# A change to a kernel

A Trainium2 kernel in raw Bass. Each change is traced through the code before it is run; then its result is given, and at the end why.

## The inputs

From the reference program:

~~~python
D_MODEL = 1024
BATCH = 1
SEQ = 256
DEPTH = 2
PLE_DIM = 256
GRID_W = 64
NA_HEADS = 8
NA_HEAD_DIM = 64
NA_ROWS = 8
NA_COLS = 16
NA_BAND = 2 * NA_COLS
NA_NCB = GRID_W // NA_COLS
NA_WIDTH = NA_HEADS * NA_HEAD_DIM
MLA_HEADS = 8
MLA_NOPE = 64
MLA_ROPE = 32
MLA_V = 64
MLA_Q_LORA = 768
MLA_KV_LORA = 256
MLA_WIDTH = MLA_HEADS * MLA_V
ROPE_THETA = 10000.0
Q_BLOCK = 128
N_IN = 3 * NA_WIDTH + MLA_Q_LORA + MLA_KV_LORA + MLA_ROPE + 2 * D_MODEL
D_FF = 2816
N_EXPERTS = 8
TOP_K = 2
D_FF_EXPERT = 3584
N_DENSE = (DEPTH + 1) // 2
N_MOE = DEPTH // 2
DEEPNORM_ALPHA = (2 * DEPTH) ** 0.25
DEEPNORM_BETA = (8 * DEPTH) ** -0.25
LN_EPS = 1e-5
RMS_EPS = 1e-6
MASK_VALUE = -1e30
DEPTH_2 = 1
HEAD_DIM = 64
N_HEADS_A = 4
N_HEADS_C = 4
N_HEADS_D = 4
CONV_CH = 4 * HEAD_DIM
CONV_K = 3
MIX_WIDTH = (N_HEADS_A + N_HEADS_C + N_HEADS_D) * HEAD_DIM + CONV_CH
N_GROUPS = MIX_WIDTH // HEAD_DIM
BLOCK = 128
CMP_LEN = 32
CMP_STRIDE = 16
CMP_HIDDEN = 256
SEL_BLOCK = 64
N_SELECT = 16
def setup_inputs(seed=0):
    out = dict(first_inputs(seed))
    for name, value in second_inputs(seed + 1).items():
        if name != "x":
            out[name + "_2"] = value
    return out
def setup_inputs(seed=0):
    import zlib
    import numpy as np
    out = dict(_drawn_inputs(seed))
    spreads = {}
    factors = {'b_gate': 8.0,
     'q_norm_g': 8.0,
     'w_uq': 2.714,
     'kv_norm_g': 8.0,
     'na_rpb': 8.0,
     'moe_b_router': 3.648,
     'b_gate_2': 8.0,
     'g_q_nsa_2': 8.0,
     'g_k_cmp_2': 8.0,
     'g_k_slc_2': 8.0,
     'g_k_win_2': 8.0,
     'pe_k_cmp_2': 7.783,
     'g_q_dil_2': 8.0,
     'g_k_dil_2': 8.0,
     'g_out_2': 3.729,
     'g_ffn_2': 4.663}
    for name, (base, spread) in spreads.items():
        noise = np.random.default_rng([zlib.crc32(name.encode()), seed]).standard_normal(out[name].shape)
        drawn = base * np.exp(spread * noise) if base else spread * noise
        out[name] = jnp.asarray(drawn.astype(out[name].dtype))
    for name, factor in factors.items():
        out[name] = (out[name] * factor).astype(out[name].dtype)
    return out
~~~

## The kernel

This version passes the check below. Parts that the changes do not touch are left out, as marked.

~~~python
from contextlib import ExitStack
import numpy as np
import concourse.bass as bass
from concourse import mybir
from concourse.alu_op_type import AluOpType as ALU
F32 = mybir.dt.float32
F32R = mybir.dt.float32r
I32 = mybir.dt.int32
U32 = mybir.dt.uint32
ACT = mybir.ActivationFunctionType
AX_X = mybir.AxisListType.X
P = 128
SEQ = 256
QT = SEQ // P
D = 1024
DT = D // P
# ... lines 17 to 21 left out
NA_H, GRID_W, NA_COLS, NA_DR, NA_DC = 8, 64, 16, 15, 31
# ... lines 23 to 40 left out
BIAS_ROWS = 6
# ... lines 42 to 67 left out
CAP = P
PASSES = -(-SEQ // CAP)
# ... lines 70 to 95 left out
def moe_unit_of(kind, g, c):
    return 2 * MOE_ORDER.index((kind, g)) + c
def turned_in(g):
    return moe_unit_of("w1", 1, 1) if g == 0 else moe_unit_of("w2", g - 1, int(g < GROUPS_E - 1))
ROWS_FETCHED = (9, 21)
# ... lines 101 to 107 stand in the diff
           "one": 1, "ln_eps": 1, "rms_eps": 1, "q_scale": A_H}
SEEN = [P * (i + 1) for i in range(QT)]
CONST2_W = {"dist": QT * SEQ, "dist_dil": QT * SEQ, "times_dil": QT * SEQ, "past": sum(SEEN),
            "dist_cmp": QT * N_CMP, "vis_cmp": QT * N_CMP}
def offsets(widths):
    out, at = {}, 0
# ... lines 114 to 124 left out
def shape_constants():
# ... lines 126 to 138 left out
    turn = np.zeros((ROPE, ROPE))
# ... lines 140 to 147 left out
    put("first_row", np.tile(np.arange(8) * PASSES * CAP, QT)[None])
    put("iota", np.arange(CAP)[None])
# ... lines 150 to 176 left out
def build(nc, t):
    with ExitStack() as ctx:
        base_of = {}
        def sb(name, shape, dt=F32):
            base_of[name] = -(-nc.sbuf_base // 32) * 32
            return ctx.enter_context(nc.sbuf_tensor(name, shape, dt))
        def parts(name, of, shape, first=0):
            return nc.alloc_sbuf_tensor_at(name, shape, F32R, offset=base_of[of] + 4 * first)
        def sem(name):
            return ctx.enter_context(nc.semaphore(name))
# ... lines 187 to 191 left out
        arena_mla = sb("arena_mla", [P, 4096])
        arena_o = sb("arena_o", [P, 2048])
        arena_bias = sb("arena_bias", [P, NA_H * BIAS_ROWS * GRID_W])
# ... lines 195 to 217 left out
        ring_lo = [parts(f"weights_rest{i}", "weight_ring", [P, SLOT], SLOT * i) for i in range(SLOTS)]
        q_na, k_na, v_na, v_mla = [tiles(a, n) for a, n in zip(cut(arena_gate, [1024] * 4), (4, 4, QT, QT))]
        ple_gates = [tiles(arena_mla[:, 2048 * l:2048 * (l + 1)], QT) for l in range(LAYERS)]
# ... lines 221 to 225 left out
        merged_parts = [parts("merged_short", "arena_mla", [P, DT, SEQ]), parts("merged_rest", "arena_mla", [P, DT, SEQ], 2048)]
        gates = [work, z]
        q_nope, q_rope, k_nope, k_rope = cut(arena_mla, [NOPE_TILES * SEQ, ROPE_TILES * SEQ, NOPE_TILES * SEQ, SEQ])
        q_nope, q_rope, k_nope = tiles(q_nope, NOPE_TILES), tiles(q_rope, ROPE_TILES), tiles(k_nope, NOPE_TILES)
        o_na, o_mla = [tiles(a, 4) for a in cut(arena_o, [1024, 1024])]
        na_bias = arena_bias[:, :].rearrange("p (h j c) -> p h j c", h=NA_H, j=BIAS_ROWS)
        lat, merged = work, work
        k_unturned = z[:, 0, :]
        in_x = [parts(name, "weight_ring", [P, DT, SEQ], SLOT * RING + 2048 * i) for i, name in enumerate(("layer_in_short", "layer_in_rest"))]
        lat_x = [parts("latents_short", "arena_o", [P, DT, SEQ]), parts("latents_rest", "probs", [P, DT, SEQ])]
        o_x = [parts("heads_short", "probs", [P, 4, SEQ]), parts("heads_rest", "probs", [P, 4, SEQ], 4 * SEQ)]
        in_w = [parts(f"layer_weights_short{b}", "weight_ring", [P, 2048], SLOT * (RING + 1) + 2048 * b) for b in range(2)]
        ff_silu = arena_mla[:, 2048:3072].rearrange("p (b s) -> p b s", b=2)
        assert base_of["arena_o"] == base_of["work"] + 5 * 4 * DT * SEQ
        ff_x_both = parts("ffn_in_both", "work", [P, 6, DT * SEQ])[:, 0:6:5, :]
        ff_up = std[:, :, :].rearrange("p t s -> p (t s)")
        ff_x = [tiles(ff_x_both[:, i, :], DT) for i in range(2)]
        ff_h = [parts("ffn_hidden_short", "arena_mla", [P, 4, 2, SEQ]), parts("ffn_hidden_rest", "probs", [P, 4, 2, SEQ])]
        assert base_of["probsT"] == base_of["probs"] + 4 * QT * 2 * SEQ
        ff_w = [parts(f"ffn_weights_short{b}", "arena_gate", [P, 2048], 2048 * (1 - b)) for b in range(2)]
        x_tok = arena_bias[:, 0:2048].rearrange("p (t d) -> p t d", t=QT)
        GROUP_W = 4 * CAP
        x_hi = parts("tokens_short", "arena_mla", [P, DT, CAP])
        x_lo = parts("tokens_rest", "arena_mla", [P, DT, CAP], DT * CAP)
        h_hi = parts("hidden_short", "arena_gate", [P, 2, 4, CAP])
        h_lo = parts("hidden_rest", "arena_gate", [P, 2, 4, CAP], 2 * GROUP_W)
        moe_h = arena_o[:, 0:GROUP_W]
        x_rows = arena_o[:, 512:512 + D]
        first_rows = arena_mla[:, 0:D]
        moe_y = arena_bias[:, 2048:2048 + D]
        shorts = [parts(f"expert_short{i}", of, [P, 2048], first) for i, (of, first) in enumerate(
            (("residual", 0), ("arena_gate", 2048), ("work", 0), ("arena_bias", 0), ("probs", 0), ("arena_mla", 2048)))]
        side_rows = nc.alloc_sbuf_tensor_at("side_rows", [P, D], F32, offset=base_of["std"])
# ... lines 259 to 265 stand in the diff
        rows_in = nc.dram_tensor("expert_rows_in", (EXPERTS * ROWS_E, D), F32, kind="Internal").ap()
        rows_out = nc.dram_tensor("expert_rows_out", (EXPERTS * ROWS_E, D), F32, kind="Internal").ap()
        pos, sel = [a.rearrange("p (t e) -> p t e", t=QT) for a in cut(arena_bias[:, 2048:2048 + 2 * QT * EXPERTS], [QT * EXPERTS] * 2)]
        const2 = {n: arena_bias[:, a:b] for n, (a, b) in CONST2_AT.items()}
        for n in ("dist", "dist_dil", "times_dil", "dist_cmp", "vis_cmp"):
# ... lines 271 to 274 left out
        qkd, qc, kc, vc, vd, cvb, cvc = cut(arena_mla, [1024, 512, 512, 512, 512, 512, 512])
        qkd = tiles(qkd, 4)
        qc, kc, vc, vd, cvb, cvc = [tiles(a, 2) for a in (qc, kc, vc, vd, cvb, cvc)]
        gu, vsw, win_k, win_v, hid, gate_l, gate_s, k_cmp, v_cmp, conv = cut(
            arena_o, [2 * (SEQ + 2), QT * VSW, 16 * N_CMP, 16 * N_CMP, 4 * N_CMP, 24, 24, N_CMP, HD, 512])
# ... lines 280 to 294 left out
        mix_x = [[parts(f"group{g}_short", "arena_mla", [P, 2, SEQ], at), parts(f"group{g}_rest", "arena_mla", [P, 2, SEQ], at + 512)]
# ... lines 296 to 308 left out
        dve_ps = [ctx.enter_context(nc.psum_tensor(f"dve_ps{i}", [P, 512], F32)) for i in range(2)]
        job_ps = [ctx.enter_context(nc.psum_tensor(f"job_ps{i}", [P, 512], F32)) for i in range(4)]
        score_ps, turn_ps, out_ps = job_ps[0:2], job_ps[2], job_ps[3]
        layer_turn_ps = [(turn_ps, dve_ps[l % 2]) for l in range(LAYERS)]
        acc_ps = job_ps
        mix_ps = dve_ps + score_ps
        def acc(j):
            return acc_ps[j // 2][:, (j % 2) * SEQ:(j % 2 + 1) * SEQ]
# ... lines 317 to 353 left out
        x_rows_here, x_rows_turned = sem("x_rows_here"), sem("x_rows_turned")
        first_rows_here = sem("first_rows_here")
        y_stored, y_picked, y_summed = sem("y_stored"), sem("y_picked"), sem("y_summed")
        put_picked, put_turned, put_ready = sem("put_picked"), sem("put_turned"), sem("put_ready")
# ... lines 358 to 364 stand in the diff
        moe_w_short, moe_dve_rest = sem("moe_w_short"), sem("moe_dve_rest")
        moe_unit_done, moe_silu_done, moe_h_full = sem("moe_unit_done"), sem("moe_silu_done"), sem("moe_h_full")
        moe_h_turned, moe_h_short, moe_h_done = sem("moe_h_turned"), sem("moe_h_short"), sem("moe_h_done")
        moe_y_copied, z_summed = sem("moe_y_copied"), sem("z_summed")
# ... lines 369 to 410 left out
        def ple_block(l):
            def dmas(slot):
                return [(tiles(slot[:, 0:2 * D], 2), panel(t["w_ple"][l], 0, D)),
                        (tiles(slot[:, 2 * D:2 * D + 2 * SEQ], 2),
# ... lines 415 to 432 left out
        def layer_plan(l):
            w = t["w_in"][l]
            out = [(two_panels(w, COL_LAT + c0) if l and c0 == 512 else halves(panel(w, COL_LAT + c0, COL_LAT + c1)),
                    "D" * ((c1 - c0) // P)) for c0, c1 in lat_blocks(l)]
            out += [(two_panels(w, COL_Q), "AAAA"), (two_panels(w, COL_K), "DDDD"), (None, "AA"),
                    (halves(panel(w, COL_ROPE, COL_ROPE + P)), "D"), (two_panels(w, COL_V), "AA"),
                    (uq_panels(t["w_uq"][l]), "AAAA"), (halves(panel(t["w_uq"][l], 512, 768)), "AA"),
                    (halves(panel(t["w_ukv"][l], 0, 1024)), "D" * NOPE_TILES + "DAA"), (None, "D")]
            out += [(two_panels(w, COL_GATE + 512 * i), "AAAA") for i in range(4)]
            out += [(halves(panel(t["w_na_o"][l], 0, D)), "D" * DT), (halves(panel(t["w_mla_o"][l], 0, D)), "D" * DT)]
            out += [(halves(panel(t["w_out"][l], 512 * i, 512 * (i + 1))), "UU") for i in range(2)]
            out += [(ple_block(l), "AAAA")]
            if l:
                out += [(None, "D" + "A" * 4)]
# ... lines 447 to 461 left out
        plan += [(None, "D")]
# ... lines 463 to 475 left out
        for at, (dmas, what) in enumerate(plan):
# ... lines 477 to 481 left out
            if dmas:
                blocks.append((dmas, {"A": (act_tile_ready, n.a), "D": (dve_tile_ready, n.d),
# ... lines 484 to 630 left out
        def _(pool):
            def load_bias(l):
                pool.dma_start(arena_bias[:, :], t["na_rpb"][l]).then_inc(bias_loaded, 16)
# ... lines 634 to 643 left out
            for l in range(LAYERS):
# ... lines 645 to 649 left out
                for i in POOL_UNITS:
# ... lines 651 to 659 left out
                    nc.gpsimd.tensor_tensor(ring_lo[block % RING][:, half], ring[:, block % RING, half], ff_w[i % 2][:, :],
                                            ALU.subtract).then_inc(pool_w_split, 1)
# ... lines 662 to 685 left out
            pool.dma_start(first_rows[0:CAP, :], rows_in[0:CAP, :]).then_inc(first_rows_here, 16)
# ... lines 687 to 693 left out
            pool.dma_start(arena_bias[:, 0:CONST2_N], t["consts2"]).then_inc(const2_loaded, 16)
            pool.dma_start(arena_bias[:, CONST2_N:CONST2_N + 6 * HD], t["w2_cmp"]).then_inc(const2_loaded, 16)
            def swap(two, done):
                pool.dma_start(two[lower, 1, :], two[upper, 0, :]).then_inc(done, 16)
                pool.dma_start(two[upper, 1, :], two[lower, 0, :]).then_inc(done, 16)
# ... lines 699 to 722 left out
        def _(pe):
# ... lines 724 to 823 left out
                            m = nc.tensor.matmul(out_ps[j["at"], p % 2 * SEQ + skip:(p % 2 + 1) * SEQ], j["v"][i], probsT[0:ks, b, i, 0:SEQ - skip],
                                                 start=i == 0, stop=two[0]["causal"] or i == tiles_k - 1, skip_group_check=skip > 0)
# ... lines 826 to 862 left out
            def merged_rows(l, after):
                for u in range(4):
# ... lines 865 to 867 left out
                    for i in range(QT):
                        for k in range(4):
                            if u < 2 and i == 0:
                                pe.wait_ge(*after(4 * c + k))
                            for p, (a, w) in enumerate(((0, short), (1, short), (0, rest))):
                                m = nc.tensor.matmul(acc_ps[2 * i + u // 2][:, :], merged_parts[a][:, 4 * c + k, i * P:(i + 1) * P], w[:, k, :],
# ... lines 874 to 926 left out
            def swiglu(f_tiles, after):
                units = ffn_units(f_tiles, n)
                for u, (kind, block, c, pair, _) in enumerate(units):
# ... lines 930 to 932 left out
                    if kind == "w2":
                        pe.wait_ge(ffn_h_ready, n.pair + pair + 1)
                        short, rest = tiles(short, 2), tiles(rest, 2)
                        for b in range(4):
                            r, half = slice(b // 2 * P, (b // 2 + 1) * P), slice(b % 2 * 512, (b % 2 + 1) * 512)
                            for k in range(2):
                                for i, (w, h) in enumerate(((short, 0), (short, 1), (rest, 0))):
                                    m = nc.tensor.matmul(acc_ps[b][:, :], ff_h[h][:, pair % 4, k, r], w[:, k, half],
# ... lines 941 to 961 left out
            def experts(turn):
                base = EXPERTS * turn
                def tokens(it, rows=x_rows):
                    for k in range(DT):
                        m = nc.tensor.transpose(job_ps[k // 4][:, (k % 4) * CAP:(k % 4 + 1) * CAP],
                                                rows[0:CAP, k * P:(k + 1) * P], const("ident"))
                    m.then_inc(x_rows_turned, 1)
                def up(it, kind, g, c):
# ... lines 970 to 978 left out
                    for k in range(4):
                        for i, (a, w) in enumerate(((x_hi, short), (x_hi, rest), (x_lo, short))):
                            m = nc.tensor.matmul(bank[0:CAP, :], a[:, 4 * c + k, :], w[:, k, :], start=(c == k == i == 0),
                                                 stop=(c == 1 and k == 3 and i == 2))
                    m.then_inc(moe_unit_done, 1)
                def turn_h(it, g):
                    pe.wait_ge(moe_h_full, it * GROUPS_E + (g + 1))
                    for j in range(4):
                        m = nc.tensor.transpose(job_ps[2 + g % 2][:, j * CAP:(j + 1) * CAP], moe_h[0:CAP, j * P:(j + 1) * P],
                                                const("ident"))
                    m.then_inc(moe_h_turned, 1)
                def down(it, g, c):
# ... lines 991 to 998 left out
                    for k in range(2):
                        for i, (h, w) in enumerate(((h_hi, short), (h_hi, rest), (h_lo, short))):
                            for n_half in range(2):
                                m = nc.tensor.matmul(dve_ps[n_half][0:CAP, :], h[:, g % 2, 2 * c + k, :],
# ... lines 1003 to 1021 left out
                def last_beside(u):
                    if u == PUT_TURNED:
                        pe.wait_ge(put_picked, turn + 1)
                        for i in range(QT):
                            m = nc.tensor.transpose(job_ps[0][0:CAP, i * P:(i + 1) * P], pick_row[:, i, :], const("ident"))
# ... lines 1027 to 1036 left out
                with pe.Fori(0, EXPERTS - 1) as e:
                    it = e + base
                    one(it)
                    pe.wait_ge(x_rows_here, 16 * (it + 1))
                    tokens(it + 1)
                    for c in range(2):
# ... lines 1043 to 1057 stand in the diff
                    done = 0
                    for c in range(2):
                        u = moe_unit_of("w2", g, c)
                        slot, half = unit_half(u)
                        if columns == 0:
                            pe.wait_ge(*rest_ready(u, it))
                        short, rest = tiles(shorts[u % SHORTS][:, :], 2), tiles(ring_lo[slot][:, half], 2)
                        for k in range(2):
# ... lines 1066 to 1072 stand in the diff
                        if columns == 1:
# ... lines 1074 to 1080 stand in the diff
                if k == DT // 2:
                    pe.wait_ge(weights_here[0], 32)
                return x_here[k // (DT // 2)], 16
            for l in range(LAYERS):
                xs = k_tiles(x)
                for i, (c0, c1) in enumerate(lat_blocks(l)):
                    if l == 0 or i == 0:
                        feature_tiles("D", weights(DT, c1 - c0, landed=l + i > 0), xs,
# ... lines 1089 to 1140 left out
                nc.tensor.matmul(dve_bank()[:, :], const("turn"), q_rope, start=True, stop=True).then_inc(dve_tile_ready, 1)
                for i in range(QT):
                    bank = act_bank()
                    for k in range(KVLT):
                        for p, (a, part) in enumerate(((w[0], 0), (w[0], 1), (w[1], 0))):
                            m = nc.tensor.matmul(bank[:, :], lat_x[part][:, QLT + k, i * P:(i + 1) * P], a[:, k, D // 2:D],
                                                 start=(k == p == 0), stop=(k == KVLT - 1 and p == 2))
                    m.then_inc(act_tile_ready, 1)
                nc.tensor.matmul(dve_bank()[:, 0:SEQ], const("turn"), k_unturned, start=True, stop=True)\
# ... lines 1150 to 1154 left out
                def beside_pair(p):
# ... lines 1156 to 1160 left out
                    else:
                        heads_w.append(weights(4, D))
# ... lines 1163 to 1166 left out
                assert layer_turn_ps[l][1] is dve_ps[(n.d + 1) % 2]
# ... lines 1168 to 1184 left out
                w_ple = weights(2, D)
                p_l = tiles(ring[:, i % RING, 2 * D:2 * D + 2 * SEQ], 2)
# ... lines 1187 to 1193 left out
                turn_rows(2 * l, dve_ps + job_ps[0:2])
                embedding(2, 4)
                if l == 0:
# ... lines 1197 to 1200 left out
                    turn_rows(2 * l + 1, act_ps + job_ps[0:2])
                else:
# ... lines 1203 to 1212 left out
                        nc.tensor.matmul(bank[:, 0:8], const("before"), sel[:, 0, 0:EXPERTS], start=True, stop=True)
# ... lines 1214 to 1223 left out
                    turn_rows(2 * l + 1, dve_ps + job_ps[0:2])
# ... lines 1225 to 1349 left out
            def split_mix(group, js, u):
# ... lines 1351 to 1355 left out
                for j in js:
                    for i in range(2):
                        for p, (w, part) in enumerate(((short, 0), (short, 1), (rest, 0))):
                            m = nc.tensor.matmul(mix_ps[j // 2][:, j % 2 * SEQ:(j % 2 + 1) * SEQ],
                                                 w[:, 2 * group + i - 4 * c, j % 4 * P:(j % 4 + 1) * P], mix_x[group][part][:, i, :],
# ... lines 1361 to 1414 left out
        def _(act):
# ... lines 1416 to 1424 left out
            def square(out, src, done, width=None):
                nc.scalar.activation(out, src, ACT.Square).then_inc(done, 1)
            def logs_and_exps():
                nc.scalar.preload_act_table_set("natural_log_exp_and_others")
            def inverse_root_of_sum(two, scale, eps, done):
                read(two[:, 0, :], ACT.Ln, bias=const(eps), scale=scale)
                act.wait_ge(act_tile_done, n.a)
                nc.scalar.activation(two[:, 1, :], two[:, 0, :], ACT.Exp, scale=-0.5).then_inc(done, 1)
# ... lines 1433 to 1447 left out
            def attention(first, pairs, fill, between=None, turns=None):
# ... lines 1449 to 1460 left out
                def copy(a):
# ... lines 1462 to 1466 left out
                    nc.scalar.activation(probsT[0:ks, a % 2, :, :].rearrange("p t s -> p (t s)")[:, 0:width],
                                         (turns[a % 2] if turns else turn_ps)[0:ks, 0:width], ACT.Copy).then_inc(probsT_copied, 1)
# ... lines 1469 to 1481 left out
            def swiglu(units, clear=False):
                for kind, _, _, pair, _ in units:
# ... lines 1484 to 1489 left out
                    for f in (2 * pair, 2 * pair + 1) if clear and 2 * pair < EXPERTS * PASSES else ():
                        group = slice(f * CAP, (f + 1) * CAP)
                        act.dma_start(rows_in[group, :], clear_rows).then_inc(rows_cleared, 16)
                        act.dma_start(rows_out[group, :], clear_rows).then_inc(rows_cleared if f else y_stored, 16)
            def expert_short(it, u, free=True):
# ... lines 1495 to 1500 left out
                nc.scalar.activation(shorts[u % SHORTS][:, :], ring[:, slot, half], ACT.Copy).then_inc(moe_w_short, 1)
            def load_rows(e, turn):
                act.dma_start(x_rows[:, :], rows_in.rearrange("(n r) d -> n r d", r=CAP)[PASSES * e + turn]).then_inc(x_rows_here, 16)
            def tokens_short(q, half):
                act.wait_ge(x_rows_turned, q + 1)
                nc.scalar.activation(x_hi[:, 4 * half:4 * half + 4, :].rearrange("p k s -> p (k s)"),
                                     job_ps[half][:, 0:GROUP_W], ACT.Copy).then_inc(moe_x_short, 1)
            def experts(turn):
                base = EXPERTS * turn
                def silu(it, g):
                    act.wait_ge(moe_unit_done, it * UNITS + (moe_unit_of("w1", g, 1) + 1))
                    nc.scalar.activation(moe_h[0:CAP, :], act_ps[0][0:CAP, 0:GROUP_W], ACT.Silu).then_inc(moe_silu_done, 1)
                def h_short(it, g):
                    act.wait_ge(moe_h_turned, it * GROUPS_E + (g + 1))
                    nc.scalar.activation(h_hi[:, g % 2].rearrange("p f s -> p (f s)"), job_ps[2 + g % 2][:, 0:GROUP_W], ACT.Copy)\
                        .then_inc(moe_h_short, 1)
                def one(it, e, last):
                    nc.scalar.activation(silu_table[:, 0:1], const("one"), ACT.Silu)
                    for u in range(UNITS):
# ... lines 1520 to 1527 left out
                            for half in range(2):
                                tokens_short(it + 1, half)
                        if u == UNITS - 1 and last:
                            act.wait_ge(last_columns, turn + 1)
# ... lines 1532 to 1540 stand in the diff
                                                         ACT.Copy)
                            m.then_inc(moe_y_copied, 1)
                        ahead = u + SHORTS
                        if ahead < UNITS:
                            expert_short(it, ahead)
                        elif not last:
                            expert_short(it + 1, ahead - UNITS)
                    if not last:
                        act.wait_ge(moe_y_copied, it + (1 - turn))
                        act.dma_start(rows_out.rearrange("(n r) d -> n r d", r=CAP)[PASSES * e + turn], moe_y[0:CAP, :])\
# ... lines 1551 to 1560 left out
            def latent_short(l, i):
# ... lines 1562 to 1565 left out
                nc.scalar.activation(in_w[i % 2][:, :], ring[:, block % RING, c * 2048:(c + 1) * 2048], ACT.Copy)\
# ... lines 1567 to 1571 left out
            for l in range(LAYERS):
# ... lines 1573 to 1577 left out
                for j in range(4):
                    read(q_na[:, j, :], ACT.Copy, scale=HD ** -0.5)
# ... lines 1580 to 1583 left out
                def in_short(i):
# ... lines 1585 to 1588 left out
                    nc.scalar.activation(in_w[i % 2][:, 0:width], ring[:, block % RING, c * 2048:c * 2048 + width], ACT.Copy)\
                        .then_inc(lat_w_short, 1)
                in_short(6)
                for i in range(QT):
                    read(v_na[:, i, :], ACT.Copy, width=512)
                in_short(7)
                for i in range(ROPE_TILES):
                    read(q_rope[:, i, :], ACT.Copy, scale=MLA_QK ** -0.5)
                in_short(8)
                for j in range(NOPE_TILES):
                    read(q_nope[:, j, :], ACT.Copy, scale=MLA_QK ** -0.5)
                    if j % 2:
                        in_short(9 + j // 2)
                for i in range(QT):
                    read(v_mla[:, i, :], ACT.Copy, width=512)
                in_short(11)
                def gate_tiles(p):
                    for s in (2 * p, 2 * p + 1):
                        read(gates[s // DT][:, s % DT, :], ACT.Identity, bias=param("b_gate")[:, l * 16 + s:l * 16 + s + 1])
                        if p + 2 < layer_pairs:
# ... lines 1609 to 1612 left out
                            nc.scalar.activation(tiles(in_w[p % 2][:, :], DT)[:, :, at], tiles(ring[:, block % RING, half], DT)[:, :, at],
                                                 ACT.Copy).then_inc(gate_w_short, 1)
# ... lines 1615 to 1620 left out
                for c in range(2):
                    act.wait_ge(*in_units(l)[IN_UNITS - 2 + c][2])
                    nc.scalar.activation(in_w[c][:, :], ring[:, heads_block % RING, c * 2048:(c + 1) * 2048], ACT.Copy)\
                        .then_inc(heads_w_short, 1)
                nc.scalar.activation(alpha_ident, const("ident"), ACT.Copy, scale=ALPHA).then_inc(alpha_ready, 1)
                units = layer_units(l)
                def short_w(i):
                    block, c, _ = units[i]
                    act.wait_ge(*weights_landed(block))
                    nc.scalar.activation(ff_w[i % 2][:, :], ring[:, block % RING, c * 2048:(c + 1) * 2048], ACT.Copy)\
# ... lines 1631 to 1635 left out
                def embedding(*js):
                    for j in js:
                        read(embedded[j % 2][:, j // 2 * 512:(j // 2 + 1) * 512], ACT.Copy, width=512)
# ... lines 1639 to 1641 left out
                for j in range(DT):
                    normed_x(l, 1, j, dve_ps + job_ps[0:2])
# ... lines 1644 to 1648 left out
                if l == 0:
                    for j in range(4):
                        gate_rows(j)
                    for i in range(QT):
                        for half in range(2):
                            read(z_rows[:, i, half * 512:(half + 1) * 512], ACT.Copy, width=512, scale=ALPHA)
# ... lines 1655 to 1659 left out
                else:
                    for i in range(QT):
                        for half in range(2):
                            read(x_tok[:, i, half * 512:(half + 1) * 512], ACT.Copy, width=512)
# ... lines 1664 to 1666 left out
                    nc.scalar.activation(z_rows, x_tok, ACT.Copy, scale=ALPHA).then_inc(rows_scaled, 1)
# ... lines 1668 to 1695 left out
                for j in range(DT):
                    if l == 0:
                        normed_x(l, 2, j, act_ps + job_ps[0:2])
# ... lines 1699 to 1701 left out
            def rooted(a, done):
                act.wait_ge(act_tile_done, n.a)
                nc.scalar.activation(a, a, ACT.Exp, scale=-0.5).then_inc(done, 1)
            def flat(a):
                return a.rearrange("p t s -> p (t s)")
            def mix_root():
                inverse_root_of_sum(std, 1.0 / D, "rms_eps", mix_root_ready)
            mix_root()
            def in2_short(u):
                block, c, _ = in2_units[u]
                act.wait_ge(*weights_landed(block))
                nc.scalar.activation(in_w[u % 2][:, :], ring[:, block % RING, c * 2048:(c + 1) * 2048], ACT.Copy)\
# ... lines 1714 to 1717 left out
            square(flat(sq_q), dve_ps[d_tiles % 2][:, :], head_squares_ready)
            act.wait_ge(dve_tile_ready, d_tiles + 2)
            square(sq_kk, dve_ps[(d_tiles + 1) % 2][:, 0:SEQ], head_squares_ready)
# ... lines 1721 to 1745 left out
            def mix_short(u):
                block, c = mix_units[u]
                act.wait_ge(*weights_landed(block))
                nc.scalar.activation(mix_w_parts[u], ring[:, block % RING, c * 2048:(c + 1) * 2048], ACT.Copy).then_inc(mix_w_short, 1)
# ... lines 1750 to 1752 left out
            def side(p):
# ... lines 1754 to 1770 left out
                elif p == 3:
# ... lines 1772 to 1774 left out
                    nc.scalar.activation(gu[:, :, 2:2 + SEQ], tiles(bank[:, :], 2), ACT.Copy).then_inc(act_tile_done, 1)
# ... lines 1776 to 1782 left out
                elif p == 5:
# ... lines 1784 to 1788 left out
                    nc.scalar.activation(v_cmp[0:N_CMP, :], bank[0:N_CMP, HD:2 * HD], ACT.Copy).then_inc(act_tile_done, 1)
# ... lines 1790 to 1815 left out
            def ffn_short(u):
                act.wait_ge(*weights_landed(first_block))
                nc.scalar.activation(ff_w[u][:, :], ring[:, first_block % RING, u * 2048:(u + 1) * 2048], ACT.Copy).then_inc(ffn_w_short, 1)
# ... lines 1819 to 1826 left out
            for j in range(DT):
                act.wait_ge(rms_ready, DT + j + 1)
                nc.scalar.activation(ff_x[0][:, j, :], z[:, j, :], ACT.Copy).then_inc(ffn_x_short, 1)
# ... lines 1830 to 1834 left out
        def _(dve):
# ... lines 1836 to 1862 left out
            def second_norm(l, summed, order=range(4)):
                for i, b in enumerate(order):
# ... lines 1865 to 1867 left out
                    else:
                        V.tensor_tensor(row_part(b), row_part(b), acc_ps[b][:, :], ALU.add).then_inc(z_ready, 1)
# ... lines 1870 to 1990 left out
            def split_in_w(l, i):
# ... lines 1992 to 1999 left out
                V.tensor_tensor(ring_lo[block % RING][:, half], ring[:, block % RING, half], in_w[i % 2][:, :], ALU.subtract)\
                    .then_inc(in_w_split, 1)
            def in_rest(l, i):
# ... lines 2003 to 2006 left out
                V.tensor_tensor(ring_lo[block % RING][:, half], ring[:, block % RING, half], in_w[i % 2][:, 0:width], ALU.subtract)\
                    .then_inc(in_w_split, 1)
            def latent_rest(l, i):
# ... lines 2010 to 2012 left out
                V.tensor_tensor(ring_lo[block % RING][:, half], ring[:, block % RING, half], in_w[i % 2][:, :], ALU.subtract)\
                    .then_inc(in_w_split, 1)
            def gate_rest(l, p):
# ... lines 2016 to 2018 left out
                V.tensor_tensor(ring_lo[block % RING][:, half], ring[:, block % RING, half], in_w[p % 2][:, :], ALU.subtract)\
                    .then_inc(in_w_split, 1)
            def split_layer_w(l, i):
# ... lines 2022 to 2028 left out
                V.tensor_tensor(ring_lo[block % RING][:, half], ring[:, block % RING, half], ff_w[i % 2][:, :], ALU.subtract)\
# ... lines 2030 to 2040 left out
            def rest_of_w(units, u):
# ... lines 2042 to 2044 left out
                V.tensor_tensor(ring_lo[block % RING][:, half], ring[:, block % RING, half], ff_w[u % 2][:, :], ALU.subtract)\
                    .then_inc(ffn_w_split, 1)
            def swiglu(units):
                w_first = [sem_value for kind, _, _, pair, (_, sem_value) in units if kind == "w2" and pair == 0][0]
                for u, (kind, _, _, pair, _) in enumerate(units):
# ... lines 2050 to 2067 left out
                    if kind == "w3":
# ... lines 2069 to 2074 left out
                        V.tensor_tensor(rest, h, short, ALU.subtract).then_inc(ffn_h_ready, 1)
# ... lines 2076 to 2080 left out
            def router():
# ... lines 2082 to 2088 left out
                V.tensor_tensor(route[:, 0:2], top[:, :, 1], top[:, :, 0], ALU.subtract).then_inc(routed, 1)
# ... lines 2090 to 2109 left out
                V.tensor_scalar(last_place, pos[:, :, EXPERTS - 1], -float((EXPERTS - 1) * PASSES * CAP), None, ALU.add)
                step(V.scalar_tensor_tensor(tiles(rank, 2), route[:, 8:12].rearrange("p (t n) -> p n t", n=2),
                                            -float(PASSES * CAP), tiles(row_f, 2), ALU.mult, ALU.add))
                step(V.tensor_scalar(route[:, 13:14], route[:, 12:13], float(CAP), None, ALU.is_gt))
                V.tensor_copy(overflow[:, :], route[:, 13:14]).then_inc(overflow_ready, 1)
            def expert_rest(it, u):
                slot, half = unit_half(u)
                dve.wait_ge(moe_w_short, it * UNITS + u + 1)
                V.tensor_tensor(ring_lo[slot][:, half], ring[:, slot, half], shorts[u % SHORTS][:, :], ALU.subtract)\
                    .then_inc(moe_dve_rest, 1)
            def tokens_rest(q, half):
                dve.wait_ge(moe_x_short, 2 * q + (half + 1))
                at = slice(4 * half, 4 * half + 4)
                V.tensor_tensor(x_lo[:, at, :].rearrange("p k s -> p (k s)"), job_ps[half][:, 0:GROUP_W],
                                x_hi[:, at, :].rearrange("p k s -> p (k s)"), ALU.subtract).then_inc(moe_x_ready, 1)
            def experts(turn):
                base = EXPERTS * turn
                def hidden(it, g):
                    dve.wait_ge(moe_silu_done, it * GROUPS_E + (g + 1))
                    dve.wait_ge(moe_unit_done, it * UNITS + (moe_unit_of("w3", g, 1) + 1))
                    V.tensor_tensor(moe_h[0:CAP, :], act_ps[1][0:CAP, 0:GROUP_W], moe_h[0:CAP, :], ALU.mult)\
                        .then_inc(moe_h_full, 1)
                def h_rest(it, g):
                    dve.wait_ge(moe_h_short, it * GROUPS_E + (g + 1))
                    V.tensor_tensor(h_lo[:, g % 2].rearrange("p f s -> p (f s)"), job_ps[2 + g % 2][:, 0:GROUP_W],
                                    h_hi[:, g % 2].rearrange("p f s -> p (f s)"), ALU.subtract).then_inc(moe_h_done, 1)
                def last_rows(it, u):
                    if u == PUT_PICKED:
                        for i in range(QT):
                            m = V.tensor_scalar(pick_row[:, i, :], const("iota"), last_place[:, i:i + 1], None, ALU.is_equal)
                        m.then_inc(put_picked, 1)
                    if u == PUT_COPIED:
                        dve.wait_ge(put_turned, turn + 1)
                        V.tensor_copy(put_row[0:CAP, :], job_ps[0][0:CAP, 0:SEQ]).then_inc(put_ready, 1)
                    if u in ROWS_SUMMED:
                        i = ROWS_SUMMED.index(u)
                        g, own = turn_gates[turn], z_rows[:, i, :]
                        dve.wait_ge(y_picked, 32 * (QT * turn + i + 1))
                        V.scalar_tensor_tensor(own, x_rows, g[:, i:i + 1], own, ALU.mult, ALU.add).then_inc(y_weighed, 1)
                        dve.wait_ge(y_weighed, QT * turn + i + 1)
                        V.scalar_tensor_tensor(own, side_rows[:, :], g[:, 2 + i:3 + i], own, ALU.mult, ALU.add)\
                            .then_inc(y_summed, 1)
# ... lines 2152 to 2168 left out
                for half in range(2 if turn else 0):
                    tokens_rest(base, half)
                for u in range(0 if turn else 3, SHORTS):
                    expert_rest(base, u)
# ... lines 2173 to 2183 stand in the diff
                        if j < DT:
                            dve.wait_ge(x_ready, DT * (2 * l - 1) + j + 1)
                            V.tensor_copy(in_x[0][:, j, :], x[:, j, :]).then_inc(in_x_short, 1)
                        if j >= 1:
                            dve.wait_ge(in_x_short, 1 + j)
                            V.tensor_tensor(in_x[1][:, j - 1, :], x[:, j - 1, :], in_x[0][:, j - 1, :], ALU.subtract)\
# ... lines 2190 to 2192 left out
                for j in range(QLT + KVLT):
# ... lines 2194 to 2203 left out
                    elif j == 3:
                        dve.wait_ge(in_x_short, 1)
                        V.tensor_tensor(in_x[1][:, :, :], x[:, :, :], in_x[0][:, :, :], ALU.subtract).then_inc(in_x_split, 1)
# ... lines 2207 to 2229 left out
                V.tensor_tensor(lat_x[1][:, :, :], lat[:, :, :], lat_x[0][:, :, :], ALU.subtract).then_inc(latents_ready, 1)
# ... lines 2231 to 2248 left out
                def heads_rest(c):
# ... lines 2250 to 2252 left out
                    V.tensor_tensor(ring_lo[block % RING][:, half], ring[:, block % RING, half], in_w[c][:, :], ALU.subtract)\
                        .then_inc(heads_w_split, 1)
                for j in range(DT):
                    V.tensor_tensor(merged[:, j, :], ready()[:, 0:SEQ], gates[0][:, j, :], ALU.mult).then_inc(dve_tile_done, 1)
                    if j == 1:
# ... lines 2258 to 2261 left out
                        V.tensor_tensor(o_x[1][:, :, :], o_mla, o_x[0][:, :, :], ALU.subtract).then_inc(heads_split, 1)
                    if j in (2, 4):
                        heads_rest(j // 2 - 1)
                    if j in (5, 7):
# ... lines 2266 to 2268 left out
                        V.tensor_tensor(ring_lo[block % RING][:, half], ring[:, block % RING, half], ff_w[j // 7][:, :], ALU.subtract)\
# ... lines 2270 to 2275 left out
                def merged_rest(j):
                    dve.wait_ge(merged_short, DT * l + j + 1)
                    V.tensor_tensor(merged_parts[1][:, j, :], merged[:, j, :], merged_parts[0][:, j, :], ALU.subtract)\
# ... lines 2279 to 2292 left out
                def token_gates():
# ... lines 2294 to 2300 left out
                    V.scalar_tensor_tensor(turn_gates[0], rank, float(CAP), kept, ALU.is_lt, ALU.mult)
                    V.scalar_tensor_tensor(turn_gates[1], rank, float(CAP), kept, ALU.is_ge, ALU.mult)
# ... lines 2303 to 2343 left out
                else:
# ... lines 2345 to 2347 left out
                    with dve.If(more > 0):
                        for turn in range(1, PASSES):
                            dve.wait_ge(y_summed, QT * turn)
                            for i, b in enumerate(PUT_ORDER):
                                dve.wait_ge(last_scattered, 4 * (turn - 1) + i + 1)
                                last_expert_added(b).then_inc(turn_added, 1)
                            dve.wait_ge(turn_added, 4 * turn)
                            V.tensor_scalar(last_place, last_place, -float(CAP), None, ALU.add).then_inc(place_moved, 1)
                            dve.wait_ge(place_moved, turn)
                            experts(turn)
                        dve.wait_ge(last_scattered, 4 * PASSES)
# ... lines 2359 to 2378 left out
            V.tensor_tensor(in_x[1][:, :, :], z[:, :, :], in_x[0][:, :, :], ALU.subtract).then_inc(in2_x_split, 1)
# ... lines 2380 to 2437 left out
            def split_group(i, group):
# ... lines 2439 to 2443 left out
                V.tensor_tensor(rest[:, :, :], normed, short[:, :, :], ALU.subtract).then_inc(mix_x_split, 1)
# ... lines 2445 to 2523 left out
            for i, (r, c0, c1) in enumerate(OUT_STEPS):
                b = 2 * r + c0 // 512
                dve.wait_ge(*((acc_ready, 4 * LAYERS - 2 + b) if b < 3 else (down_used, total.w)))
                V.tensor_copy(out_rows[:, r, c0:c1], acc_ps[b][:, c0 % 512:c0 % 512 + c1 - c0]).then_inc(out_ready, 1)
            assert n.d == total.d and a_tiles[0] == total.a, (n.d, total.d, a_tiles, total.a)
def lay_out(inputs):
# ... lines 2530 to 2537 left out
    parts = {
# ... lines 2539 to 2585 left out
~~~

## The check

Each version is built for the chip and then run in the instruction-level simulator with its race detector on. The run must end, and the outputs must be finite and agree with the reference within bounds. A version can fail by a data race, a semaphore race, a deadlock, NaN or inf, wrong values, a read of memory that it has not written, or a refusal by the build. The simulator fills memory that was never written with NaN and refuses most reads of bytes that still belong to an earlier tile. The race detector takes semaphore waits and drains, with what follows from them, as order. Queue order serves between TensorE's matmuls and transposes, except in the row-tile case below; on another engine it does not order a compute instruction's write after an earlier compute instruction's read, whatever the distance. It also counts as data races, when nothing orders them, two engines on one PSUM bank and 32-partition quadrant, reads included; two matmuls from different row tiles of one tiling mode into one bank and quadrant; and two Pool instructions in which different Q7 cores both read or both write the same 16 partitions, the cores being counted from each operand's start partition. A wait on an engine's compute instruction covers its earlier compute instructions. Most reads of SBUF or PSUM bytes last written under another tensor's name are refused, padding included.

## Change 1, to the kernel above

~~~diff
--- before.py
+++ after.py
@@ -101,7 +101,7 @@
 PUT_PICKED, PUT_TURNED, PUT_COPIED = 5, 8, 11
 ROWS_SUMMED = (14, 26)
 PUT_ORDER = (0, 2, 1, 3)
-PUT_BEHIND = 9
+PUT_BEHIND = 8
 STICK_FILL = 4
 CONST_W = {"ident": 128, "ones": 128, "head_mean": 128, "before": 128, "from_here": 128,
            "cos": SEQ, "sin": SEQ, "turn": P, "na_mask": GRID_W, "first_row": QT * 8, "iota": CAP, "iota8": 8,
@@ -259,7 +259,8 @@
         assert base_of["tmp"] == base_of["std"] + 4 * 2 * SEQ
         picked_rows = [x_rows, side_rows[:, :]]
         pick_row, put_row = arena_o[:, 1536:1792].rearrange("p (t c) -> p t c", t=QT), parts("put_row", "arena_o", [P, SEQ], 1792)
-        last_short, last_rest = parts("last_rows_short", "arena_bias", [P, D], 2048), parts("last_rows_rest", "arena_mla", [P, D])
+        last_short, last_rest = parts("last_rows_short", "arena_bias", [P, 512], 2048), parts("last_rows_rest", "arena_mla", [P, 512])
+        put_row_whole = arena_o[:, 1792:2048]
         clear_rows = arena_mla[:, 3072:3072 + D]
         ROWS_E = PASSES * CAP
         ROWS_CLEAR = 16 * (2 * EXPERTS * PASSES - 1)
@@ -358,7 +359,7 @@
         last_columns = sem("last_columns")
         heads_short, heads_split = sem("heads_short"), sem("heads_split")
         heads_w_short, heads_w_split = sem("heads_w_short"), sem("heads_w_split")
-        last_y_short, last_y_split = [sem(f"last_y_short{i}") for i in range(2)], [sem(f"last_y_split{i}") for i in range(2)]
+        last_y_short, last_y_split, last_y = sem("last_y_short"), sem("last_y_split"), sem("last_y")
         last_scattered, turn_added = sem("last_scattered"), sem("turn_added")
         y_weighed, place_moved = sem("y_weighed"), sem("place_moved")
         moe_x_short, moe_x_ready = sem("moe_x_short"), sem("moe_x_ready")
@@ -1043,15 +1044,19 @@
                         down(it, GROUPS_E - 1, c)
                 it = base + EXPERTS - 1
                 one(it, last_beside)
-                def put_back(columns):
-                    at = slice(columns * 512, (columns + 1) * 512)
+                def left_put_back():
                     for part, done in ((last_short, last_y_short), (last_rest, last_y_split)):
-                        pe.wait_ge(done[columns], turn + 1)
-                        for b in PUT_ORDER[2 * columns:2 * columns + 2]:
-                            m = nc.tensor.matmul(acc_ps[b][:, :], put_row[0:CAP, b // 2 * P:(b // 2 + 1) * P], part[0:CAP, at],
+                        pe.wait_ge(done, turn + 1)
+                        for b in PUT_ORDER[0:2]:
+                            m = nc.tensor.matmul(acc_ps[b][:, :], put_row[0:CAP, b // 2 * P:(b // 2 + 1) * P], part[0:CAP, :],
                                                  start=part is last_short, stop=part is last_rest)
                             if part is last_rest:
                                 m.then_inc(last_scattered, 1)
+                def right_put_back():
+                    pe.wait_ge(last_y, turn + 1)
+                    for b in PUT_ORDER[2:4]:
+                        nc.tensor.matmul(acc_ps[b][:, :], put_row_whole[0:CAP, b // 2 * P:(b // 2 + 1) * P],
+                                         moe_y[0:CAP, 512:1024], start=True, stop=True).then_inc(last_scattered, 1)
                 g = GROUPS_E - 1
                 pe.wait_ge(moe_h_done, it * GROUPS_E + (g + 1))
                 for columns in range(2):
@@ -1066,7 +1071,7 @@
                             for i, (h, w) in enumerate(((h_hi, short), (h_hi, rest), (h_lo, short))):
                                 if columns == 1 and done == PUT_BEHIND:
                                     pe.wait_ge(put_ready, turn + 1)
-                                    put_back(0)
+                                    left_put_back()
                                 m = nc.tensor.matmul(dve_ps[columns][0:CAP, :], h[:, g % 2, 2 * c + k, :],
                                                      w[:, k, columns * 512:(columns + 1) * 512], start=False, stop=c == k == 1 and i == 2)
                                 done += 1
@@ -1074,7 +1079,7 @@
                             m.then_inc(moe_unit_done, 1)
                     if columns == 0:
                         m.then_inc(last_columns, 1)
-                put_back(1)
+                right_put_back()
             pe.wait_ge(x_here[0], 16)
             pe.wait_ge(first_weights, 16)
             def first_pieces(k):
@@ -1532,9 +1537,9 @@
                         elif u == UNITS - 1:
                             act.wait_ge(moe_unit_done, it * UNITS + UNITS)
                         if u == UNITS - 1 and last:
-                            nc.scalar.activation(last_short[0:CAP, 0:512], dve_ps[0][0:CAP, :], ACT.Copy).then_inc(last_y_short[0], 1)
+                            nc.scalar.activation(last_short[0:CAP, :], dve_ps[0][0:CAP, :], ACT.Copy).then_inc(last_y_short, 1)
                             act.wait_ge(moe_unit_done, it * UNITS + UNITS)
-                            nc.scalar.activation(last_short[0:CAP, 512:1024], dve_ps[1][0:CAP, :], ACT.Copy).then_inc(last_y_short[1], 1)
+                            nc.scalar.activation(moe_y[0:CAP, 512:1024], dve_ps[1][0:CAP, :], ACT.Copy).then_inc(last_y, 1)
                         elif u == UNITS - 1:
                             for half in range(2):
                                 m = nc.scalar.activation(moe_y[0:CAP, half * 512:(half + 1) * 512], dve_ps[half][0:CAP, :],
@@ -2173,11 +2178,8 @@
                 with dve.Fori(0, EXPERTS - 1) as e:
                     one(e + base, False)
                 one(base + EXPERTS - 1, True)
-                for columns in range(2):
-                    at = slice(columns * 512, (columns + 1) * 512)
-                    dve.wait_ge(last_y_short[columns], turn + 1)
-                    V.tensor_tensor(last_rest[0:CAP, at], dve_ps[columns][0:CAP, :], last_short[0:CAP, at], ALU.subtract)\
-                        .then_inc(last_y_split[columns], 1)
+                dve.wait_ge(last_y_short, turn + 1)
+                V.tensor_tensor(last_rest[0:CAP, :], dve_ps[0][0:CAP, :], last_short[0:CAP, :], ALU.subtract).then_inc(last_y_split, 1)
             for l in range(LAYERS):
                 if l:
                     for j in range(DT + 1):
~~~

### Trace

1. The diff, in order.
 - `PUT_BEHIND` goes from 9 to 8: the point in the last unit's second-column loop where the put-back is inserted.
 - `last_short` and `last_rest` shrink from `[P, D]` to `[P, 512]`, at arena_bias 2048 and arena_mla 0. A new view `put_row_whole = arena_o[:, 1792:2048]` appears.
 - The semaphore pairs `last_y_short[2]` and `last_y_split[2]` become single ones, and `last_y` is new.
 - On PE, `put_back(columns)` becomes `left_put_back` (banks `PUT_ORDER[0:2]`) and `right_put_back` (banks `PUT_ORDER[2:4]`). The right one reads `put_row_whole` and `moe_y[0:CAP, 512:1024]`.
 - The two call sites are renamed.
 - On ACT, the second copy goes to `moe_y[0:CAP, 512:1024]` and increments `last_y`.
 - On DVE, the two subtractions become one, over `dve_ps[0]`.

2. `PUT_BEHIND`. Per `columns` pass `done` restarts at 0 and counts c (2) × k (2) × i (3) = 12 matmuls. Value 9 was c=1, k=1, i=0; value 8 is c=1, k=0, i=2. Is anything missing one matmul earlier? The needed waits stand in the same place: `pe.wait_ge(put_ready, turn + 1)`, then the waits inside `left_put_back`. The unit c=1 rest wait is taken only when `columns == 0`, so it is already past. The group open in `dve_ps[1]` is another bank than job_ps[0] and job_ps[2], so a `start` there clears no bits of it. Closed.

3. Can the earlier point deadlock? `left_put_back` waits on `last_y_short` and `last_y_split`. ACT makes the first after `act.wait_ge(last_columns, turn + 1)`, which PE raises at the end of columns 0, before done=8 of columns 1. DVE makes the second after `one(base + EXPERTS - 1, True)`. The unit increment between points 8 and 9 does not exist: `m.then_inc(moe_unit_done, 1)` comes at the end of each c, and both points lie inside c=1. So what DVE and ACT may need is equally available. No cycle arises from the move.

4. Semaphore counts. For turn 0, `last_y_short` reaches 1 by one ACT increment, `last_y_split` 1 by one DVE increment, and `last_y` 1 by one ACT increment; each wait is for turn + 1 = 1. For turn 1 each asks 2 and has one more increment. `last_y_short` is now waited on by PE and by DVE, with a single incrementer, so no second source meets the wait. `last_scattered` gets two increments from the left on `last_rest` matmuls and two from the right, 4 per turn. That agrees with `dve.wait_ge(last_scattered, 4 * (turn - 1) + i + 1)` and `4 * PASSES`. The order is 0, 2, 1, 3 as before.

5. Bounds and sizes. `last_short[0:CAP, :]` is 512 wide, and `dve_ps[0][0:CAP, :]` is 512 wide. `part[0:CAP, :]` gives N=512, one bank. `put_row_whole[0:CAP, b // 2 * P:(b // 2 + 1) * P]` for b=1 takes columns 0:128 and for b=3 takes 128:256, within 256. `moe_y` is arena_bias[2048:3072], so columns 512:1024 are arena_bias 2560:3072, which no longer overlaps `last_short` at 2048:2560.

6. PSUM order on the right. Banks job_ps[1] and job_ps[3] are written after `pe.wait_ge(last_y, turn + 1)`. The readers of job_ps[3], `h_short` and `h_rest`, are covered by `moe_h_done`. `dve_ps[1]` is now read by ACT alone after `moe_unit_done` reaches `it * UNITS + UNITS`. The removed DVE read of it took with it the wait `last_y_short[1]`, which nothing else needs. PE's later writes to `dve_ps[1]` follow `last_y`. Closed.

7. Operand types of the right matmul. `put_row_whole` and `moe_y` are both views of F32 arenas, so the pair is plain fp32, with PE reading SBUF and writing PSUM, which the Trainium skill's PSUM page allows. One group per bank with `start=True, stop=True` clears its own bank's bits and overwrites. The values would be no less exact than the split pair.

8. Who writes `moe_y[.., 512:1024]` before PE reads it, and under which name? ACT writes `nc.scalar.activation(moe_y[0:CAP, 512:1024], dve_ps[1][0:CAP, :], ACT.Copy).then_inc(last_y, 1)`, under arena_bias. PE reads arena_bias after `last_y`. The names agree. The old store of `moe_y` by DMA for the preceding expert touched the same bytes that `last_short` used before, so the hazard has the same bytes and the same engine; its guarding lines are partly left out.

9. Who writes `put_row_whole`? The only printed write of these bytes for the row matrix is on DVE at `PUT_COPIED`: `V.tensor_copy(put_row[0:CAP, :], job_ps[0][0:CAP, 0:SEQ]).then_inc(put_ready, 1)`. There `put_row` is `parts("put_row", "arena_o", [P, SEQ], 1792)`, and `parts` calls `nc.alloc_sbuf_tensor_at(name, shape, F32R, ...)`. That is a tensor of its own, named `put_row`, over floats 1792 to 2047 of `arena_o`. The new view is `arena_o[:, 1792:2048]`, a slice of the tensor `arena_o`. The bytes are the same and the names differ.

10. Could a write under `arena_o` come between? `put_row_whole` is a name first introduced by this diff, and no hunk writes it. `x_rows` covers arena_o 512:1536, `pick_row` 1536:1792, and `moe_h` 0:512, so none reaches 1792. The put matrix has to be the data there, since the left half reads `put_row` with the same columns in the same phase. At `right_put_back` the last writer is therefore the DVE copy under `put_row`.

11. Does the order help? `put_ready` is awaited before `left_put_back`, earlier in the PE stream, so there is no race on these bytes. But the check refuses most reads of bytes last written under another tensor's name, and this is such a read. The left half avoids it by reading `put_row` itself.

12. When is it met? `experts(0)` on PE calls `right_put_back()` at its end without a condition, so the first matmul, b=1 of turn 0, performs the read on every schedule. Steps 2 to 8 found no race, hang or count fault ahead of it. The forecast is a refusal at the read of `put_row_whole` over bytes written as `put_row`.

Verdict before the run: it reads memory that it has not written, or goes out of bounds (chance of passing: 5 in 100).

### Result

The version read memory that it had not written, or went out of bounds.

~~~text
RuntimeError: Attempt to read data for sbuf tensor arena_o (id: 12) accessed memory that's potentially conflicting with
  - put_row_82 (line 184, 
~~~

## Trying a fix

Steps 9 to 12 found this fault. The message names `arena_o` as the tensor read and `put_row_82` as the conflicting one, then is cut: `put_row_whole` slices `arena_o`, while DVE wrote those bytes as `put_row`. A repair must supply an F32 copy written under the name that PE reads.

~~~diff
--- before.py
+++ after.py
@@ -261,5 +261,5 @@
         pick_row, put_row = arena_o[:, 1536:1792].rearrange("p (t c) -> p t c", t=QT), parts("put_row", "arena_o", [P, SEQ], 1792)
         last_short, last_rest = parts("last_rows_short", "arena_bias", [P, 512], 2048), parts("last_rows_rest", "arena_mla", [P, 512])
-        put_row_whole = arena_o[:, 1792:2048]
+        put_row_whole = arena_mla[:, 512:768]
         clear_rows = arena_mla[:, 3072:3072 + D]
         ROWS_E = PASSES * CAP
@@ -2180,4 +2180,6 @@
                 one(base + EXPERTS - 1, True)
                 dve.wait_ge(last_y_short, turn + 1)
+                dve.wait_ge(put_ready, turn + 1)
+                V.tensor_copy(put_row_whole[0:CAP, :], put_row[0:CAP, :])
                 V.tensor_tensor(last_rest[0:CAP, :], dve_ps[0][0:CAP, :], last_short[0:CAP, :], ALU.subtract).then_inc(last_y_split, 1)
             for l in range(LAYERS):
~~~

DVE now writes the view under `arena_mla`, in bytes that the narrower `last_rest` gave up. `last_y_short` puts the copy after the last use of `x_hi`; `put_ready` orders its read of `put_row`; PE's wait on `last_y_split` covers it. Later writers likely already wait for `last_scattered`, since the old right half read there until its end. The remaining risk is a second fault in left-out lines, or in the plain fp32 pair. Chance of passing: 85 in 100.

The patched version passed the check.

The patched version passed; it was not run on a chip. The patch cures the fault under the check's rule: PE reads `put_row_whole` under `arena_mla`, where DVE wrote it. The values stay the same. It adds a DVE copy, and since `last_y_split` covers that copy, the left put-back now waits for it too, though only the right half needs it. The forecast's remark on later writers and `last_scattered` was a guess at left-out lines. Its "must" was too strong: a right half that went back to reading `put_row` with the split pair, as before the change, would also meet the rule, at the price of the plain fp32 matmul.

## Why change 1 failed

The check's text gives the rule that decides the case: most reads of bytes last written under another tensor's name are refused. Before the change, both halves of the put-back read the row matrix as `put_row`, the name under which DVE had written it, so the put-back read them under no second name.

A chip would likely be unharmed (not run): `put_ready` already orders write and read. The bytes are results of `is_equal`, transposed, each 0 or 1, and 0 and 1 should be the same bits in either format. On that reading the repair satisfies the checker's name rule rather than curing a wrong number.

The trace in hindsight. The forecast reached the real cause. Steps 9 and 11 decided it and hold: same bytes, two names, and order through `put_ready` does not lift the refusal; step 12 named the first read. The recounts also hold: 12 matmuls per pass, point 8 at c=1, k=0, i=2, four `last_scattered` per turn, `moe_y` right half at arena_bias 2560 to 3071. Steps 3 and 8 rest partly on left-out lines: the body of DVE's `one` and the guard of the `moe_y` store. The patched version keeps the earlier insertion point, the merged semaphores and the plain fp32 right matmul, which settles for the check the doubts of steps 2 to 7.

To carry over. When a change adds a second view of bytes that an aliasing tensor already covers, find which name wrote those bytes last before each read; a semaphore wait that orders the two does not satisfy this check.
